# A change to a kernel

A Trainium2 kernel in Tile for eight cores. Each change is traced through the code before it is run; then its result is given, and at the end why.

## The reference

~~~python
import math
import jax, jax.numpy as jnp
from jax import lax
import numpy as np
D_MODEL = 1024
BATCH = 1
SEQ = 512
DEPTH = 2
N_MIXERS = 2
N_CONV = (DEPTH + 1) // 2
N_ATTN = DEPTH // 2
CONV_WIDTH = 31
N_HEADS = 8
HEAD_DIM = D_MODEL // (2 * N_HEADS)
V_DIM = 2 * HEAD_DIM
Q_BLOCK = 128
NUM_BUCKETS = 32
MAX_EXACT = NUM_BUCKETS // 2
MAX_DISTANCE = 128
D_FF = int(math.ceil(8 * D_MODEL / 3 / 256) * 256)
PLE_DIM = 256
EPS = 1e-6
kernel_name = "hybrid_conformer_diffattn_trunk"
def rms_norm(x, g):
    xf = x.astype(jnp.float32)
    y = xf * lax.rsqrt(jnp.mean(xf * xf, axis=-1, keepdims=True) + EPS)
    return (y * g.astype(jnp.float32)).astype(x.dtype)
def layer_norm(x, g, b):
    xf = x.astype(jnp.float32)
    mu = jnp.mean(xf, axis=-1, keepdims=True)
    xc = xf - mu
    var = jnp.mean(xc * xc, axis=-1, keepdims=True)
    y = xc * lax.rsqrt(var + EPS) * g.astype(jnp.float32) + b.astype(jnp.float32)
    return y.astype(x.dtype)
def conformer_conv(x, w_pw1, b_pw1, dw_w, dw_b, ln_g, ln_b, w_pw2, b_pw2):
    a = x @ w_pw1 + b_pw1
    u = a[..., :D_MODEL] * jax.nn.sigmoid(a[..., D_MODEL:])
    u = lax.conv_general_dilated(
        u, dw_w[:, None, :].astype(u.dtype), window_strides=(1,),
        padding=[(CONV_WIDTH - 1, 0)],
        dimension_numbers=("NWC", "WIO", "NWC"),
        feature_group_count=D_MODEL) + dw_b
    u = jax.nn.silu(layer_norm(u, ln_g, ln_b))
    return u @ w_pw2 + b_pw2
def t5_bucket(dist):
    n = jnp.maximum(dist, 0)
    is_small = n < MAX_EXACT
    nf = jnp.maximum(n, 1).astype(jnp.float32)
    large = MAX_EXACT + (jnp.log(nf / MAX_EXACT) / math.log(MAX_DISTANCE / MAX_EXACT)
                         * (NUM_BUCKETS - MAX_EXACT)).astype(jnp.int32)
    large = jnp.minimum(large, NUM_BUCKETS - 1)
    return jnp.where(is_small, n, large)
def diff_attention(x, w_qkv, q_g, k_g, lq1, lk1, lq2, lk2, sub_g, w_o, rel_bias, lambda_init):
    B, S, _ = x.shape
    qkv = x @ w_qkv
    q, k, v = jnp.split(qkv, 3, axis=-1)
    q = rms_norm(q.reshape(B, S, N_HEADS, 2, HEAD_DIM), q_g) * (HEAD_DIM ** -0.5)
    k = rms_norm(k.reshape(B, S, N_HEADS, 2, HEAD_DIM), k_g)
    v = v.reshape(B, S, N_HEADS, V_DIM)
    q = jnp.transpose(q, (0, 2, 3, 1, 4))
    k = jnp.transpose(k, (0, 2, 3, 1, 4))
    v = jnp.transpose(v, (0, 2, 1, 3))
    lam = (jnp.exp(jnp.sum(lq1.astype(jnp.float32) * lk1.astype(jnp.float32)))
           - jnp.exp(jnp.sum(lq2.astype(jnp.float32) * lk2.astype(jnp.float32)))
           + lambda_init)
    n_blk = S // Q_BLOCK
    qb = jnp.moveaxis(q.reshape(B, N_HEADS, 2, n_blk, Q_BLOCK, HEAD_DIM), 3, 0)
    k_pos = jnp.arange(S, dtype=jnp.int32)
    def block(args):
        q_blk, bi = args
        q_pos = bi * Q_BLOCK + jnp.arange(Q_BLOCK, dtype=jnp.int32)
        dist = q_pos[:, None] - k_pos[None, :]
        bias = jnp.transpose(rel_bias[t5_bucket(dist)], (2, 0, 1)).astype(jnp.float32)
        logits = jnp.einsum('bhcqd,bhckd->bhcqk', q_blk, k).astype(jnp.float32)
        logits = logits + bias[None, :, None]
        logits = jnp.where(dist >= 0, logits, -jnp.inf)
        probs = jax.nn.softmax(logits, axis=-1)
        w = probs[:, :, 0] - lam * probs[:, :, 1]
        return jnp.einsum('bhqk,bhkd->bhqd', w.astype(v.dtype), v)
    outs = lax.map(block, (qb, jnp.arange(n_blk, dtype=jnp.int32)))
    o = jnp.transpose(outs, (1, 0, 3, 2, 4)).reshape(B, S, N_HEADS, V_DIM)
    o = rms_norm(o, sub_g) * (1.0 - lambda_init)
    return o.reshape(B, S, N_HEADS * V_DIM) @ w_o
def swiglu(x, w_gate, w_up, w_down):
    return (jax.nn.silu(x @ w_gate) * (x @ w_up)) @ w_down
def setup_float32(seed: int = 0) -> dict:
    key = jax.random.key(0)
    ks = iter(jax.random.split(key, 64))
    f32 = jnp.float32
    def nrm(shape, scale):
        return jax.random.normal(next(ks), shape, f32) * scale
    def gain(shape):
        return 1.0 + nrm(shape, 0.05)
    D = D_MODEL
    return {
        "x": nrm((BATCH, SEQ, D), 1.0),
        "p": nrm((DEPTH, BATCH, SEQ, PLE_DIM), 1.0),
        "conv_norm_g": gain((N_CONV, D)),
        "conv_w_pw1": nrm((N_CONV, D, 2 * D), D ** -0.5),
        "conv_b_pw1": nrm((N_CONV, 2 * D), 0.02),
        "conv_dw_w": nrm((N_CONV, CONV_WIDTH, D), CONV_WIDTH ** -0.5),
        "conv_dw_b": nrm((N_CONV, D), 0.02),
        "conv_ln_g": gain((N_CONV, D)),
        "conv_ln_b": nrm((N_CONV, D), 0.02),
        "conv_w_pw2": nrm((N_CONV, D, D), D ** -0.5),
        "conv_b_pw2": nrm((N_CONV, D), 0.02),
        "attn_norm_g": gain((N_ATTN, D)),
        "attn_w_qkv": nrm((N_ATTN, D, 3 * D), D ** -0.5),
        "attn_q_norm_g": gain((N_ATTN, HEAD_DIM)),
        "attn_k_norm_g": gain((N_ATTN, HEAD_DIM)),
        "attn_lambda_q1": nrm((N_ATTN, HEAD_DIM), 0.1),
        "attn_lambda_k1": nrm((N_ATTN, HEAD_DIM), 0.1),
        "attn_lambda_q2": nrm((N_ATTN, HEAD_DIM), 0.1),
        "attn_lambda_k2": nrm((N_ATTN, HEAD_DIM), 0.1),
        "attn_sub_norm_g": gain((N_ATTN, V_DIM)),
        "attn_w_o": nrm((N_ATTN, D, D), D ** -0.5),
        "rel_bias": nrm((NUM_BUCKETS, N_HEADS), 0.5),
        "ffn_norm_g": gain((DEPTH, D)),
        "ffn_w_gate": nrm((DEPTH, D, D_FF), D ** -0.5),
        "ffn_w_up": nrm((DEPTH, D, D_FF), D ** -0.5),
        "ffn_w_down": nrm((DEPTH, D_FF, D), D_FF ** -0.5),
        "ple_norm_g": gain((DEPTH, D)),
        "ple_w_gate": nrm((DEPTH, D, D), D ** -0.5),
        "ple_w_proj": nrm((DEPTH, PLE_DIM, D), PLE_DIM ** -0.5),
    }
def reference_float32(x, p, conv_norm_g, conv_w_pw1, conv_b_pw1, conv_dw_w, conv_dw_b, conv_ln_g,
              conv_ln_b, conv_w_pw2, conv_b_pw2, attn_norm_g, attn_w_qkv, attn_q_norm_g,
              attn_k_norm_g, attn_lambda_q1, attn_lambda_k1, attn_lambda_q2, attn_lambda_k2,
              attn_sub_norm_g, attn_w_o, rel_bias, ffn_norm_g, ffn_w_gate, ffn_w_up, ffn_w_down,
              ple_norm_g, ple_w_gate, ple_w_proj):
    h = x
    for i in range(DEPTH):
        j = i // N_MIXERS
        if i % N_MIXERS == 0:
            u = rms_norm(h, conv_norm_g[j])
            h = h + conformer_conv(u, conv_w_pw1[j], conv_b_pw1[j], conv_dw_w[j], conv_dw_b[j],
                                   conv_ln_g[j], conv_ln_b[j], conv_w_pw2[j], conv_b_pw2[j])
        else:
            lambda_init = 0.8 - 0.6 * math.exp(-0.3 * i)
            u = rms_norm(h, attn_norm_g[j])
            h = h + diff_attention(u, attn_w_qkv[j], attn_q_norm_g[j], attn_k_norm_g[j],
                                   attn_lambda_q1[j], attn_lambda_k1[j], attn_lambda_q2[j],
                                   attn_lambda_k2[j], attn_sub_norm_g[j], attn_w_o[j],
                                   rel_bias, lambda_init)
        u = rms_norm(h, ffn_norm_g[i])
        h = h + swiglu(u, ffn_w_gate[i], ffn_w_up[i], ffn_w_down[i])
        gate = jax.nn.sigmoid(rms_norm(h, ple_norm_g[i]) @ ple_w_gate[i])
        h = h + gate * (p[i] @ ple_w_proj[i])
    return h
_drawn_inputs = setup_float32
def setup_float32(seed=0):
    import zlib
    import numpy as np
    out = dict(_drawn_inputs(seed))
    spreads = {}
    factors = {'conv_b_pw1': 3.077,
     'conv_ln_b': 3.371,
     'attn_q_norm_g': 3.123,
     'attn_k_norm_g': 3.233,
     'attn_lambda_k1': 2.939,
     'attn_lambda_k2': 4.573,
     'attn_sub_norm_g': 2.749,
     'ple_norm_g': 5.69}
    for name, (base, spread) in spreads.items():
        noise = np.random.default_rng([zlib.crc32(name.encode()), seed]).standard_normal(out[name].shape)
        drawn = base * np.exp(spread * noise) if base else spread * noise
        out[name] = __import__('jax').numpy.asarray(drawn.astype(out[name].dtype))
    for name, factor in factors.items():
        out[name] = (out[name] * factor).astype(out[name].dtype)
    return out
def setup_inputs():
    return {k: jnp.asarray(v).astype(jnp.bfloat16) for k, v in setup_float32(0).items()}
def reference(**inputs):
    out = reference_float32(**{k: v.astype(jnp.float32) for k, v in inputs.items()})
    return jax.tree.map(lambda v: v.astype(jnp.bfloat16), out)
~~~

## The kernel

This version passes the check below. Parts that the changes do not touch are left out, as marked.

~~~python
import contextlib
import math
import numpy as np
import concourse.bass as bass
from concourse import mybir
from concourse.masks import make_identity
AF = mybir.ActivationFunctionType
ALU = mybir.AluOpType
AX = mybir.AxisListType
BF = mybir.dt.bfloat16
F32 = mybir.dt.float32
H = mybir.dt.float16
I32 = mybir.dt.int32
MAGIC = 1597463007.0
RC = (1.876339316563275, -1.251581544281001, 0.37524306284942643)
G = [list(range(8))]
A8 = ("core_a", "core_b", "hbm")
EPS = 1e-6
LINIT = 0.8 - 0.6 * math.exp(-0.3 * 1)
NEG = -1.0e30
def input_shard_spec():
    return {
        "p": (None, None, A8, None),
        "conv_dw_w": (None, None, A8),
        "conv_dw_b": (None, A8),
        "rel_bias": (None, A8),
        "ffn_w_gate": (None, None, A8),
        "ffn_w_up": (None, None, A8),
        "ffn_w_down": (None, A8, None),
    }
def _onehot():
    n = np.arange(0, 512)
    nf = np.maximum(n, 1).astype(np.float32)
    large = 16 + (np.log(nf / np.float32(16)) / np.float32(math.log(8.0)) * np.float32(16)).astype(np.int32)
    large = np.minimum(large, 31)
    bucket = np.where(n < 16, n, large)
    oh = np.zeros((33, 640), np.float32)
    for i in range(640):
        d = 511 - i
        oh[bucket[d] if d >= 0 else 32, i] = 1.0
    import ml_dtypes
    return oh.astype(ml_dtypes.bfloat16)
def _bc(ap, n):
    return bass.AP(tensor=ap.tensor, offset=ap.offset, ap=[list(a) for a in ap.ap] + [[0, n]])
def _bcmid(ap, n):
    a = [list(x) for x in ap.ap]
    return bass.AP(tensor=ap.tensor, offset=ap.offset, ap=[a[0], [0, n]] + a[1:])
def kernel(tc, ins, outs):
    nc = tc.nc
    E = mybir.EngineType
    V, S, P, T = nc.vector, nc.scalar, nc.gpsimd, nc.tensor
    out = outs[0]
    with contextlib.ExitStack() as es:
        wp = es.enter_context(tc.sbuf_pool(name="w", bufs=1))
        ap_ = es.enter_context(tc.sbuf_pool(name="act", bufs=1))
        tp = es.enter_context(tc.sbuf_pool(name="tmp", bufs=2))
        pp = es.enter_context(tc.psum_pool(name="ps", bufs=8))
        dp = es.enter_context(tc.tile_pool(name="dr", bufs=1, space=bass.MemoryType.DRAM))
        def bank(shape=(128, 512), dt=F32):
            return pp.tile(list(shape), dt, name="bank", tag="bank")
        def dep_on(inst, dep, cls=mybir.DependencyClass.Sync):
            if dep is not None:
                tc.add_manual_dep(
                    inst.ins, dep.ins.name, mybir.DependencyInfo(cls, mybir.DependencyReason.DATA), reason="order"
                )
        def load(dst, src, dep=None):
            i = nc.sync.dma_start(out=dst, in_=src if isinstance(src, bass.AP) else src[:])
            dep_on(i, dep)
            return i
        SETS = {"exp": "natural_log_exp_and_others", "silu": "silu_and_others"}
        NOSYNC = mybir.DependencyClass.NoSync
        act_state = {"pre": S.preload_act_table_set(SETS["silu"]), "users": []}
        def act_set(name):
            pre = S.preload_act_table_set(SETS[name])
            for u in act_state["users"]:
                dep_on(pre, u, NOSYNC)
            act_state.update(pre=pre, users=[])
        def act(dst, src, func, **kw):
            i = S.activation(dst, src, func, **kw)
            if func in (AF.Ln, AF.Exp, AF.Silu, AF.Tanh):
                dep_on(i, act_state["pre"], NOSYNC)
                act_state["users"].append(i)
            return i
        pid = nc.sync.partition_id()
        early = wp.tile([128, 8, 1024], BF, name="early", tag="wpg")
        xt = [early[:, i, :] for i in range(4)]
        rA = wp.tile([128, 128], BF, name="rowsA")
        rB = wp.tile([128, 128], BF, name="rowsB")
        rC = wp.tile([8, 128], BF, name="rowsC")
        V.memset(rA[:], 0.0)
        rows = {"dw": 0, "db": 31, "lg": 32, "lb": 40, "b2": 48}
        def v8(a):
            return a.rearrange("(k c) -> k c", c=128)
        def xload(i):
            load(xt[i], ins["x"][0][i * 128 : (i + 1) * 128, :])
# ... lines 96 to 98 left out
        pw1 = wp.tile([128, 8, 2, 128], BF, name="pw1", tag="wpp")
        w1v = ins["conv_w_pw1"][0].rearrange("(k p) (t c) -> p k t c", p=128, t=2)
        brep = wp.tile([1, 2, 128], BF, name="brep")
# ... lines 102 to 110 left out
        xs = wp.tile([64, 1024], BF, name="xs")
        load(xs[:], ins["x"][0][bass.ds(pid * 64, 64), :])
        ident = wp.tile([128, 128], BF, name="ident")
        make_identity(nc, ident[:])
        identh = wp.tile([128, 128], H, name="identh")
        anti = wp.tile([128, 128], BF, name="anti")
        P.memset(anti[:], 0.0)
        P.affine_select(
            out=anti[:], in_=anti[:], compare_op=ALU.not_equal, fill=1.0, base=-127, pattern=[[1, 128]], channel_multiplier=1
        )
        id32 = wp.tile([128, 32], H, name="id32")
        def late_consts():
            for q in range(4):
                act(id32[q * 32 : q * 32 + 32, :], ident[q * 32 : q * 32 + 32, q * 32 : q * 32 + 32], AF.Copy)
            act(identh[:], ident[:], AF.Copy)
        warm = wp.tile([128, 512], BF, name="warm")
        V.memset(warm[:], 0.0)
        def spin(n, w=512):
            b = bank()
            for _ in range(n):
                T.matmul(b[:, 0:w], warm[:, 0:128], warm[:, 0:w], start=True, stop=True)
        bones = wp.tile([128, 128], BF, name="bones")
        P.memset(bones[:], 0.0)
        P.memset(bones[0:64, 0:64], 1.0)
        P.memset(bones[64:128, 64:128], 1.0)
        epst = wp.tile([128, 1], F32, name="epst")
        P.memset(epst[:], EPS)
        onesb = wp.tile([1, 128], BF, name="onesb")
        V.memset(onesb[:], 1.0)
        ones = wp.tile([128, 128], BF, name="ones")
        V.memset(ones[:], 1.0)
        onesh = wp.tile([128, 128], H, name="onesh")
        V.memset(onesh[:], 1.0)
        def rsqrt(dst, src, n, scale, bias=None):
            l = tp.tile([128, n], F32, name=f"ln{n}")
            act(l[:], src, AF.Ln, scale=scale, bias=epst[:] if bias is None else bias)
            return act(dst, l[:], AF.Exp, scale=-0.5)
        def vrsqrt(dst, v, n):
            y = tp.tile([128, n], F32, name=f"rsy{n}")
            V.tensor_scalar(y[:].bitcast(I32), v.bitcast(I32), -0.5, MAGIC, ALU.mult, ALU.add)
            t = tp.tile([128, n], F32, name=f"rst{n}")
            c = tp.tile([128, n], F32, name=f"rsc{n}")
            V.tensor_tensor(t[:], y[:], v, ALU.mult)
            V.tensor_tensor(t[:], t[:], y[:], ALU.mult)
            V.scalar_tensor_tensor(c[:], t[:], RC[1] / RC[2], t[:], ALU.add, ALU.mult)
            V.tensor_scalar(c[:], c[:], RC[2], RC[0], ALU.mult, ALU.add)
            V.tensor_tensor(dst, y[:], c[:], ALU.mult)
        vec = wp.tile([128, 128], F32, name="vecA")
        vech = wp.tile([128, 128], H, name="vecAh")
        vcg = wp.tile([128, 8], F32, name="vcg")
        def cv(nm, n=8):
            return vec[:, rows[nm] : rows[nm] + n]
        def cvh(nm, n=8):
            return vech[:, rows[nm] : rows[nm] + n]
        upad = [ap_.tile([128, 288], H, name=f"upad{i}") for i in range(2)]
        V.memset(upad[0][:, 0:30], 0.0)
        brepf = ap_.tile([128, 2, 128], BF, name="brepf")
        wdg = ap_.tile([128, 31, 32], H, name="wdg")
        xTs = [ap_.tile([128, 8, 128], H, name=f"xT{i}", tag=["rcv0", "rcv2", "rcv4", "ev0True"][i]) for i in range(4)]
        sx = ap_.tile([128, 4], F32, name="sx")
        rx = ap_.tile([128, 4], F32, name="rx")
        def xstat(i):
            j = tp.tile([128, 1024], BF, name="sqx", tag="vq")
            act(j[:], xt[i], AF.Square, accum_out=sx[:, i : i + 1])
        def xprep(i):
            b = bank((128, 8, 128), BF)
            for k in range(8):
                T.transpose(b[:, k, :], xt[i][:, k * 128 : (k + 1) * 128], ident[:])
            for f in range(2):
                sl = slice(4 * f, 4 * f + 4)
                V.tensor_tensor(xTs[i][:, sl, :], b[:, sl, :], _bc(vcg[:, sl], 128), ALU.mult)
        def glu_mm(q):
            ps = bank((128, 256))
            for k in range(8):
                T.matmul(
                    ps[:],
                    xTs[q][:, k, :],
                    pw1[:, k, :, :].rearrange("p t c -> p (t c)"),
                    start=(k == 0),
                    stop=(k == 7),
                )
            return ps
        def glu(q, ps):
            ag = tp.tile([128, 2, 128], F32, name="ag", tag="rq")
# ... lines 195 to 202 left out
            t = tp.tile([128, 128], H, name="sgx")
            act(t[:], ag[:, 1, :], AF.Tanh, scale=0.5)
            u = tp.tile([128, 128], H, name="u")
            V.scalar_tensor_tensor(u[:], t[:], 1.0, ag[:, 0, :], ALU.add, ALU.mult)
            return u
        def glu_tr(q, u):
            b = bank((128, 128), H)
            T.transpose(b[:], u[:], identh[:])
            o = 30 + 128 * (q % 2)
            V.tensor_copy(upad[q // 2][:, o : o + 128], b[:])
            if q == 1:
                act(upad[1][:, 0:30], b[:, 98:128], AF.Copy)
        def conv(hv):
            ps = pcs[hv] = [bank() for _ in range(4)]
            for t in range(8):
                for i in range(4):
                    for j in range(4):
# ... lines 220 to 229 left out
                        )
        def conv_out(hv):
            for i in range(4):
                if i % 2:
                    act(parts[hv][i // 2][:, i % 2, :], pcs[hv][i][:, 0:256], AF.Copy)
                else:
                    V.tensor_copy(parts[hv][i // 2][:, i % 2, :], pcs[hv][i][:, 0:256])
        def conv_sum(hv):
            pc = bank((128, 256))
            for i in range(4):
                T.matmul(pc[i * 32 : i * 32 + 32, :], id32[:], parts[hv][i // 2][:, i % 2, :], start=True, stop=True, skip_group_check=True)
            h = 256 * hv
            V.tensor_scalar(cs[:, h : h + 128], pc[:, 0:128], 0.5, cv("db", 1), ALU.mult, ALU.add)
            act(cs[:, h + 128 : h + 256], pc[:, 128:256], AF.Identity, scale=0.5, bias=cv("db", 1))
        cs = ap_.tile([128, 512], H, name="cs")
        h0 = ap_.tile([128, 8, 64], F32, name="h0")
        parts = [
            [ap_.tile([128, 2, 256], H, name=f"part{hv}{i}", tag=["snd0", "snd2", "snd4", "hid"][2 * hv + i]) for i in range(2)]
# ... lines 248 to 259 left out
        vx = ap_.tile([128, 4], F32, name="vx")
# ... lines 261 to 297 left out
        def wload(name, src, k, n, dep, chunk=2):
            tag = {"wo": "pw2", "pw2": "pw2"}.get(name, name.rstrip("01"))
            t = wp.tile([128, k, n], BF, name=name, tag=tag)
            sv = src[0 : k * 128, :].rearrange("(k p) n -> p k n", p=128)
            for a in range(0, k, chunk):
                load(t[:, a : a + chunk, :], sv[:, a : a + chunk, :], dep)
            return t
        pw2 = wload("pw2", ins["conv_w_pw2"][0], 8, 1024, None)
        cr = ap_.tile([128, 8, 64], H, name="cr")
        def a2a(dst, src):
            with tc.collective(replica_groups=G, shared_outs=[dst], sems=1) as cc:
                inc = cc.remote_dma_broadcast_einops(dst, src, remote_sem=cc.sems[0], rearrange="R p S f -> S p R f")
                cc.wait_inc(cc.sems[0], inc, acquire=[dst])
        a2a(cr[:], cs[:].rearrange("p (s f) -> p s f", s=8))
        def sum_bcast(ps, src, w=None):
            for k in range(8):
                i = T.matmul(ps, (w or ones)[:], src[:, k, :], start=(k == 0), stop=(k == 7))
            return i
        def ffn_weights(l, dep, dep2, dep0=None):
            wg = wload(f"wg{l}", ins["ffn_w_gate"][l], 8, 352, dep0, 8)
            wu = wload(f"wu{l}", ins["ffn_w_up"][l], 8, 352, dep, 8)
            wd = wp.tile([128, 3, 1024], BF, name=f"wd{l}", tag="wd")
            load(wd[:, 0:2, :], ins["ffn_w_down"][l][0:256, :].rearrange("(k p) n -> p k n", p=128), dep2)
            load(wd[0:96, 2, :], ins["ffn_w_down"][l][256:352, :], dep2)
            return wg, wu, wd
        pm1 = bank((128, 64))
        first = sum_bcast(pm1[:], cr, onesh)
        sqc = tp.tile([128, 8, 64], BF, name="sq")
        act(sqc[:, 0:4, :], cr[:, 0:4, :], AF.Square)
        V.tensor_tensor(sqc[:, 4:8, :], cr[:, 4:8, :], cr[:, 4:8, :], ALU.mult)
        pm2 = bank((128, 64))
        sum_bcast(pm2[:], sqc)
        ffw = [ffn_weights(0, first, first), None]
        P.memset(rB[:], 0.0)
        load(rB[0:8, :], v8(ins["attn_norm_g"][0]))
# ... lines 333 to 337 left out
        load(rB[42:43, :], ins["attn_sub_norm_g"])
        for i, nm in enumerate(["q1", "k1", "q2", "k2"]):
            load(rB[64 + i : 65 + i, 0:64], ins[f"attn_lambda_{nm}"])
        mu = ap_.tile([128, 64], H, name="mu")
        V.tensor_scalar(mu[:], pm1[:], 1.0 / 1024, None, ALU.mult)
        m2 = ap_.tile([128, 64], F32, name="m2")
        V.scalar_tensor_tensor(m2[:], pm1[:], 1.0 / 1024, mu[:], ALU.mult, ALU.mult)
        vv = ap_.tile([128, 64], F32, name="vv")
        V.scalar_tensor_tensor(vv[:], pm2[:], 1.0 / 1024, m2[:], ALU.mult, ALU.subtract)
        V.tensor_scalar(vv[:], vv[:], 0.0, EPS, ALU.max, ALU.add)
        rl = ap_.tile([128, 64], H, name="rl")
        xg = ap_.tile([128, 8, 64], H, name="xg")
        V.tensor_tensor(xg[:], cr[:], _bcmid(mu[:], 8), ALU.subtract)
        vrsqrt(rl[:], vv[:], 64)
        ys = ap_.tile([128, 8, 64], H, name="ys")
        yn = [tp.tile([128, 4, 64], H, name=f"y{hf}") for hf in range(2)]
        for hf in (1, 0):
            V.tensor_tensor(yn[hf][:], xg[:, 4 * hf : 4 * hf + 4, :], _bcmid(rl[:], 4), ALU.mult)
        for k in range(4, 8):
            act(ys[:, k, :], yn[1][:, k - 4, :], AF.Silu, scale=cv("lg")[:, k : k + 1], bias=cv("lb")[:, k : k + 1])
        for k in range(4):
            V.tensor_scalar(yn[0][:, k, :], yn[0][:, k, :], cv("lg")[:, k : k + 1], cv("lb")[:, k : k + 1], ALU.mult, ALU.add)
        act(ys[:, 0:4, :], yn[0][:], AF.Silu)
        vecB = wp.tile([128, 128], F32, name="vecB")
        pv = bank((128, 128), BF)
        T.transpose(pv[:], rB[:], ident[:])
        V.tensor_copy(vecB[:], pv[:])
        def gB(o, n=8):
            return vecB[:, o : o + n]
        NP = 4
        def proj_resid(w, a, hres, nm):
            h = ap_.tile([128, 8, 64], F32, name=nm)
            for j in range(NP):
                ps = bank((128, 2, 64))
                for d in range(2):
                    for k in range(8):
                        dd = 2 * j + d
                        T.matmul(ps[:, d, :], w[:, k, dd * 128 : (dd + 1) * 128], a[:, k, :], start=(k == 0), stop=(k == 7))
                sl = slice(2 * j, 2 * j + 2)
                V.tensor_tensor(h[:, sl, :], ps[:], hres[:, sl, :], ALU.add)
            return h
        def norm_send(h, g, nm, want_v=False):
            hg = [ap_.tile([128, 2, 64], H, name=f"{nm}hg{j}", tag=f"hg{j}") for j in range(NP)]
            ev = [ap_.tile([128, 8, 2, 64], H, name=f"{nm}ev{j}", tag=f"ev{j}{nm != 'at'}") for j in range(NP)]
            sq = tp.tile([128, 8, 64], BF, name="sq")
            for j in range(NP):
                sl = slice(2 * j, 2 * j + 2)
                V.tensor_tensor(hg[j][:], h[:, sl, :], _bc(g[:, sl], 64), ALU.mult)
                act(sq[:, sl, :], h[:, sl, :], AF.Square)
            pm = bank((128, 64))
            sum_bcast(pm[:], sq)
            nst = 2 if want_v else 1
            st = ap_.tile([128, nst, 64], H, name=nm + "st")
            v = tp.tile([128, 64], F32, name="vst")
            V.tensor_scalar(v[:], pm[:], 1.0 / 1024, EPS, ALU.mult, ALU.add)
            if want_v:
                V.tensor_scalar(st[:, 1, :].bitcast(BF), v[:], 64.0 * EPS, None, ALU.mult)
            vrsqrt(st[:, 0, :], v[:], 64)
            est = ap_.tile([128, 8, nst, 64], H, name=nm + "est")
            with tc.collective(replica_groups=G, shared_outs=[e[:] for e in ev] + [est[:]], sems=NP + 1) as cc:
                incs = []
                for j in range(NP):
                    incs.append(
                        cc.remote_dma_broadcast_einops(ev[j][:], hg[j][:], remote_sem=cc.sems[j], repeat="R p d t -> S p R d t")
                    )
                incs.append(
                    cc.remote_dma_broadcast_einops(est[:], st[:], remote_sem=cc.sems[NP], repeat="R p d t -> S p R d t")
                )
                for j in range(NP):
                    cc.wait_inc(cc.sems[j], incs[j], acquire=[ev[j][:]])
                cc.wait_inc(cc.sems[NP], incs[NP], acquire=[est[:]])
            return ev, est
        def rhs(ev, k):
            return ev[k // 2][:, :, k % 2, :]
        def tok(t):
            return t.rearrange("p (r t) -> p r t", r=8)
        def ple_weights(l, dep):
            pt = wp.tile([64, 256], BF, name=f"p{l}")
            load(pt[:], ins["p"][l][0], dep)
            wpp = wload(f"wpp{l}", ins["ple_w_proj"][l], 2, 1024, dep)
            wpg = wload(f"wpg{l}", ins["ple_w_gate"][l], 8, 1024, dep)
            return wpg, wpp, pt
        def ple_proj(l, w):
# ... lines 421 to 424 left out
            pT = ap_.tile([128, 2, 64], BF, name=f"pT{l}")
            V.tensor_copy(pT[:], b[:])
            ps = bank((128, 8, 64))
            for d in range(8):
                for k in range(2):
                    T.matmul(ps[:, d, :], wpp[:, k, d * 128 : (d + 1) * 128], pT[:, k, :], start=(k == 0), stop=(k == 1))
            pr = ap_.tile([128, 8, 64], H, name=f"pr{l}")
            V.tensor_scalar(pr[:], ps[:], 0.5, None, ALU.mult)
            return pr
        PIECES = [(0, 2), (2, 4), (4, 6), (6, 7), (7, 8)]
        def ffn_ple(l, h, ev, est, hook, odt):
            wg, wu, wd = ffw[l]
            rb = est[:, :, 0, :]
            hid = ap_.tile([128, 3, 512], H, name=f"hid{l}", tag="hid")
            M = [128, 128, 96]
            for m in range(3):
# ... lines 441 to 449 left out
                gn = tp.tile([128, 512], H, name="gn")
                V.tensor_tensor(tok(gn[0:mm, :]), tok(a[0:mm, :]), rb[0:mm], ALU.mult)
                sg = tp.tile([128, 512], H, name="sg")
                act(sg[0:mm, :], gn[0:mm, :], AF.Silu)
                un = tp.tile([128, 512], H, name="un")
                V.tensor_tensor(tok(un[0:mm, :]), tok(b[0:mm, :]), rb[0:mm], ALU.mult)
                V.tensor_tensor(hid[0:mm, m, :], un[0:mm, :], sg[0:mm, :], ALU.mult)
            snd = [ap_.tile([128, b - a, 512], H, name=f"snd{l}{a}", tag=f"snd{a}") for a, b in PIECES]
            rcv = [ap_.tile([128, 8, b - a, 64], H, name=f"rcv{l}{a}", tag=f"rcv{a}") for a, b in PIECES]
            for half in range(2):
# ... lines 460 to 471 left out
                for dd in range(4):
# ... lines 473 to 480 left out
                    else:
                        act(o, bk[dd][:], AF.Copy)
            with tc.collective(replica_groups=G, shared_outs=[r[:] for r in rcv], sems=len(PIECES)) as cc:
                incs = [
# ... lines 485 to 496 left out
            h2 = ap_.tile([128, 8, 64], F32, name=f"h2{l}", tag="h2")
            hp = ap_.tile([128, 8, 64], F32, name=f"hp{l}", tag="hp")
            hg = ap_.tile([128, 8, 64], H, name=f"phg{l}", tag="phg")
            sq = tp.tile([128, 8, 64], BF, name="sq")
# ... lines 501 to 503 left out
            for j, (a, b) in enumerate(PIECES):
                ps = bank((128, 2, 64))
                sl = slice(a, b)
                for r in range(8):
                    T.matmul(ps[:, 0 : b - a, :], identh[:], rcv[j][:, r, :, :], start=(r == 0), stop=(r == 7))
                V.tensor_tensor(h2[:, sl, :], ps[:, 0 : b - a, :], h[:, sl, :], ALU.add)
                V.tensor_tensor(hg[:, sl, :], h2[:, sl, :], _bc(g[:, sl], 64), ALU.mult)
                act(sq[:, sl, :], h2[:, sl, :], AF.Square)
                for k in range(a, b):
                    T.matmul(pm[:], ones[:], sq[:, k, :], start=(k == 0), stop=(k == 7))
                for k in range(a, b):
                    for d in range(8):
                        T.matmul(
                            pz[d // 4][:, d % 4, :],
                            wpg[:, k, d * 128 : (d + 1) * 128],
                            hg[:, k, :],
                            start=(k == 0 and d % 4 == 0),
                            stop=(k == 7),
                            skip_group_check=True,
                        )
                V.tensor_tensor(hp[:, sl, :], h2[:, sl, :], pr[:, sl, :], ALU.add)
            rz = tp.tile([128, 64], F32, name="rz")
            vz = tp.tile([128, 64], F32, name="vst")
            V.tensor_scalar(vz[:], pm[:], 1.0 / 1024, EPS, ALU.mult, ALU.add)
            vrsqrt(rz[:], vz[:], 64)
            h3 = ap_.tile([128, 8, 64], odt, name=f"h3{l}")
            for hf in range(2):
                sl = slice(hf * 4, hf * 4 + 4)
                z = tp.tile([128, 4, 64], H, name="z")
                V.tensor_tensor(z[:], pz[hf][:], _bcmid(rz[:], 4), ALU.mult)
                t = tp.tile([128, 4, 64], H, name="zt")
                act(t[:], z[:], AF.Tanh, scale=0.5)
                q = tp.tile([128, 4, 64], H, name="zq")
                V.tensor_tensor(q[:], t[:], pr[:, sl, :], ALU.mult)
                V.tensor_tensor(h3[:, sl, :], q[:], hp[:, sl, :], ALU.add)
            return h3
        h1 = proj_resid(pw2, ys, h0, "h1")
        ev, est = norm_send(h1, gB(8), "f0")
        att = {}
        def hook0(dep):
            w = ple_weights(0, dep)
            wq = wp.tile([128, 8, 3, 128], BF, name="wqkv")
            sv = ins["attn_w_qkv"][0].rearrange("(k p) (t c) -> p k t c", p=128, t=3)
            for t in range(3):
                load(wq[:, :, t, :], sv[:, :, t, bass.ds(pid * 128, 128)], dep)
            att["wq"] = wq
            oh = wp.tile([33, 640], BF, name="oh")
            load(oh[:], nc.inline_tensor(_onehot(), name="onehot_dist")[:])
            tab = wp.tile([33, 1], BF, name="tab")
            V.memset(tab[:], NEG)
            load(tab[0:32, :], ins["rel_bias"])
            rv = wp.tile([1, 640], BF, name="rv")
            for a, n in ((0, 512), (512, 128)):
                b = bank((1, 512))
                T.matmul(b[:, 0:n], tab[:], oh[:, a : a + n], start=True, stop=True)
                V.tensor_copy(rv[:, a : a + n], b[:, 0:n])
            rvd = dp.tile([640], BF, name="rvd")
            load(rvd[:].unsqueeze(0), rv[:])
            tb = wp.tile([128, 512], BF, name="tb")
            rva = rvd[:]
            load(tb[:], bass.AP(tensor=rva.tensor, offset=rva.offset, ap=[[1, 128], [1, 512]]))
            att["tb"] = tb
            lp = wp.tile([64, 2], F32, name="lp")
            V.tensor_tensor(lp[:, 0:1], vecB[0:64, 64:65], vecB[0:64, 65:66], ALU.mult)
            V.tensor_tensor(lp[:, 1:2], vecB[0:64, 66:67], vecB[0:64, 67:68], ALU.mult)
            att["lp"] = lp
            return w
        h3 = ffn_ple(0, h1, ev, est, hook0, F32)
        ev, est = norm_send(h3, gB(0), "at", want_v=True)
        act_set("exp")
        onesf = wp.tile([64, 128], F32, name="onesf")
        V.memset(onesf[:], 1.0)
        pl = bank((128, 2))
        T.matmul(pl[:], onesf[:], att["lp"][:], start=True, stop=True)
        el = wp.tile([128, 2], F32, name="el")
        act(el[:], pl[:], AF.Exp)
        coef = wp.tile([128, 2], F32, name="coef")
        V.memset(coef[:, 0:1], 1.0)
        V.tensor_scalar(coef[:, 1:2], el[:, 1:2], el[:, 0:1], -LINIT, ALU.subtract, ALU.add)
        gq = wp.tile([128, 1], F32, name="gq")
        V.tensor_scalar(gq[:], gB(40, 1), 0.125, None, ALU.mult)
        gk = gB(41, 1)
        gs = wp.tile([128, 1], F32, name="gs")
        V.tensor_scalar(gs[:], gB(42, 1), 1.0 - LINIT, None, ALU.mult)
        wq, tb = att["wq"], att["tb"]
        pq, pk, pvv = bank(), bank(), bank()
        for k in range(8):
            for ps, t in ((pq, 0), (pk, 1)):
                first = T.matmul(tok(ps[:]), wq[:, k, t, :], rhs(ev, k), start=(k == 0), stop=(k == 7))
        wo = wload("wo", ins["attn_w_o"][0], 8, 1024, first)
        ffw[1] = ffn_weights(1, first, first, first)
        evr = ap_.tile([1, 8, 64], BF, name="evr")
        V.tensor_copy(evr[:], est[0:1, :, 1, :].bitcast(BF))
        qk = []
        for ps, g, nm in ((pq, gq[:], "q"), (pk, gk, "k")):
            sq = tp.tile([128, 512], BF, name="sqq")
            act(sq[:], ps[:], AF.Square)
            b = bank()
            T.matmul(b[:], ones[0:1, :], evr[:].rearrange("p r t -> p (r t)"), start=True, stop=False)
            T.matmul(b[:], bones[:], sq[:], start=False, stop=True)
            r = tp.tile([128, 512], F32, name="rq")
            rsqrt(r[:], b[:], 512, 1.0 / 64, 0.0)
            n = ap_.tile([128, 512], H, name=nm + "n")
            V.scalar_tensor_tensor(n[:], ps[:], g, r[:], ALU.mult, ALU.mult)
            qk.append(n)
        for k in range(8):
            T.matmul(tok(pvv[:]), wq[:, k, 2, :], rhs(ev, k), start=(k == 0), stop=(k == 7))
        qn, kn = qk
        vT = ap_.tile([128, 512], H, name="vT")
        V.tensor_tensor(tok(vT[:]), tok(pvv[:]), est[:, :, 0, :], ALU.mult)
        lg = {}
        def logits(qt):
            n = (qt + 1) * 128
            for c in range(2):
                b = bank()
                T.matmul(b[:, 0:n], anti[:], tb[:, 512 - n : 512], start=True, stop=False)
                T.matmul(
                    b[:, 0:n],
                    qn[c * 64 : c * 64 + 64, qt * 128 : qt * 128 + 128],
                    kn[c * 64 : c * 64 + 64, 0:n],
                    start=False,
                    stop=True,
                )
                lg[qt, c] = b
        po = {}
        on = ap_.tile([128, 512], H, name="on")
        pr_ = {}
        def soft(qt):
            n = (qt + 1) * 128
            nm = tp.tile([128, 2], F32, name="nm")
            sm = tp.tile([128, 2], F32, name="sm")
            es_ = []
            for c in range(2):
                b = lg[qt, c]
                V.tensor_reduce(nm[:, c : c + 1], b[:, 0:n], AX.X, ALU.max, negate=True)
                e = tp.tile([128, 512], H, name=f"e{c}")
                act(e[:, 0:n], b[:, 0:n], AF.Exp, bias=nm[:, c : c + 1], accum_out=sm[:, c : c + 1])
                es_.append(e)
            ri = tp.tile([128, 2], F32, name="ri")
            V.reciprocal(ri[:], sm[:])
            dg = []
            for c in range(2):
                d = tp.tile([128, 128], H, name=f"dg{c}")
                V.tensor_scalar(d[:], identh[:], ri[:, c : c + 1], coef[:, c : c + 1], ALU.mult, ALU.mult)
                dg.append(d)
            pr_[qt] = (es_, dg)
        def combine(qt):
            es_, dg = pr_[qt]
            wps = bank((128, 4, 128))
            for kt in range(qt + 1):
                for c in range(2):
                    T.matmul(wps[:, kt, :], es_[c][:, kt * 128 : kt * 128 + 128], dg[c][:], start=(c == 0), stop=(c == 1))
            ws = tp.tile([128, 4, 128], H, name="ws")
            if qt % 2:
                act(ws[:, 0 : qt + 1, :], wps[:, 0 : qt + 1, :], AF.Copy)
            else:
                V.tensor_copy(ws[:, 0 : qt + 1, :], wps[:, 0 : qt + 1, :])
            if qt // 2 not in po:
                po[qt // 2] = bank((128, 256))
            for kt in range(qt + 1):
                T.matmul(
                    po[qt // 2][:, (qt % 2) * 128 : (qt % 2) * 128 + 128],
                    vn[:, kt, :],
                    ws[:, kt, :],
                    start=(kt == 0),
                    stop=(kt == qt),
                )
        def subnorm(hf):
            p_ = po[hf]
            sq = tp.tile([128, 256], BF, name="sqo")
            act(sq[:], p_[:], AF.Square)
            b = bank((128, 256))
            T.matmul(b[:], ones[:], sq[:], start=True, stop=True)
            r = tp.tile([128, 256], F32, name="ro")
            rsqrt(r[:], b[:], 256, 1.0 / 128)
            V.scalar_tensor_tensor(on[:, hf * 256 : hf * 256 + 256], p_[:], gs[:], r[:], ALU.mult, ALU.mult)
        logits(3)
        b = bank((128, 4, 128), H)
        for i in range(4):
            T.transpose(b[:, i, :], vT[:, i * 128 : (i + 1) * 128], identh[:])
        vn = ap_.tile([128, 4, 128], H, name="vn")
        V.tensor_copy(vn[:], b[:])
        soft(3)
        logits(2)
        soft(2)
        combine(3)
        logits(1)
        soft(1)
        combine(2)
        logits(0)
        soft(0)
        subnorm(1)
        combine(1)
        combine(0)
        subnorm(0)
        orc = ap_.tile([128, 8, 64], H, name="orc")
        a2a(orc[:], on[:].rearrange("p (s f) -> p s f", s=8))
        act_set("silu")
        h4 = proj_resid(wo, orc, h3, "h4")
        ev, est = norm_send(h4, gB(16), "f1")
        h6 = ffn_ple(1, h4, ev, est, lambda dep: ple_weights(1, dep), BF)
        falls = []
        fts = []
        for j in range(NP):
# ... lines 708 to 710 left out
            ft = ap_.tile([64, 256], BF, name=f"ft{j}", tag=["snd0", "snd2", "snd4", "hid"][j])
            V.tensor_copy(ft[:], b[:])
            fts.append(ft)
            falls.append(wp.tile([64, 8, 256], BF, name=f"fall{j}", tag=["wg", "wu", "wd", "pw2"][j])[:])
        with tc.collective(replica_groups=G, shared_outs=falls, sems=NP) as cc:
# ... lines 716 to 726 left out
~~~

## The check

Each version is built for the chip and then run in the instruction-level simulator with its race detector on. The run must end, and the outputs must be finite and agree with the reference within bounds. A version can fail by a data race, a semaphore race, a deadlock, NaN or inf, wrong values, a read of memory that it has not written, or a refusal by the build. The simulator fills memory that was never written with NaN and refuses most reads of bytes that still belong to an earlier tile. Tile gives a tile its slot at its first write; tiles of one tag take their slots in the order in which the code first writes them, while other ready work may be reordered; a deadlock over slots is found when the kernel is built. The race detector takes semaphore waits and drains, with what follows from them, as order. Queue order serves between TensorE's matmuls and transposes, except in the row-tile case below; on another engine it does not order a compute instruction's write after an earlier compute instruction's read, whatever the distance. It also counts as data races, when nothing orders them, two engines on one PSUM bank and 32-partition quadrant, reads included; two matmuls from different row tiles of one tiling mode into one bank and quadrant; and two Pool instructions in which different Q7 cores both read or both write the same 16 partitions, the cores being counted from each operand's start partition. A wait on an engine's compute instruction covers its earlier compute instructions. Most reads of SBUF or PSUM bytes last written under another tensor's name are refused, padding included.

## Change 1, to the kernel above

~~~diff
--- before.py
+++ after.py
@@ -135,6 +135,10 @@
         P.memset(bones[64:128, 64:128], 1.0)
         epst = wp.tile([128, 1], F32, name="epst")
         P.memset(epst[:], EPS)
+        def spin_on(n, t, w):
+            b = bank()
+            for _ in range(n):
+                T.matmul(b[:, 0:w], warm[:, 0:128], t, start=True, stop=True)
         onesb = wp.tile([1, 128], BF, name="onesb")
         V.memset(onesb[:], 1.0)
         ones = wp.tile([128, 128], BF, name="ones")
@@ -533,6 +537,8 @@
                 V.tensor_tensor(z[:], pz[hf][:], _bcmid(rz[:], 4), ALU.mult)
                 t = tp.tile([128, 4, 64], H, name="zt")
                 act(t[:], z[:], AF.Tanh, scale=0.5)
+                if l == 0:
+                    spin_on(5, z[:], 256)
                 q = tp.tile([128, 4, 64], H, name="zq")
                 V.tensor_tensor(q[:], t[:], pr[:, sl, :], ALU.mult)
                 V.tensor_tensor(h3[:, sl, :], q[:], hp[:, sl, :], ALU.add)
@@ -586,116 +592,186 @@
         gs = wp.tile([128, 1], F32, name="gs")
         V.tensor_scalar(gs[:], gB(42, 1), 1.0 - LINIT, None, ALU.mult)
         wq, tb = att["wq"], att["tb"]
-        pq, pk, pvv = bank(), bank(), bank()
+        attn = tc.manual_schedule(engines={E.Activation, E.DVE, E.PE})
+        attn.__enter__()
+        X = [bank((128, 2, 256)) for _ in range(2)]
+        pvv = bank()
         for k in range(8):
-            for ps, t in ((pq, 0), (pk, 1)):
-                first = T.matmul(tok(ps[:]), wq[:, k, t, :], rhs(ev, k), start=(k == 0), stop=(k == 7))
+            for hv in range(2):
+                for t in range(2):
+                    first = T.matmul(
+                        X[hv][:, t, :].rearrange("p (r t) -> p r t", r=4),
+                        wq[:, k, t, :],
+                        ev[k // 2][:, 4 * hv : 4 * hv + 4, k % 2, :],
+                        start=(k == 0 and t == 0),
+                        stop=(k == 7),
+                        skip_group_check=True,
+                    )
         wo = wload("wo", ins["attn_w_o"][0], 8, 1024, first)
         ffw[1] = ffn_weights(1, first, first, first)
-        evr = ap_.tile([1, 8, 64], BF, name="evr")
-        V.tensor_copy(evr[:], est[0:1, :, 1, :].bitcast(BF))
-        qk = []
-        for ps, g, nm in ((pq, gq[:], "q"), (pk, gk, "k")):
+        qn = [ap_.tile([128, 256], H, name=f"qn{i}") for i in range(2)]
+        kn = [ap_.tile([128, 256], H, name=f"kn{i}") for i in range(2)]
+        sqq, pb, rr = [], [], []
+        def qk_sq(hv):
             sq = tp.tile([128, 512], BF, name="sqq")
-            act(sq[:], ps[:], AF.Square)
-            b = bank()
-            T.matmul(b[:], ones[0:1, :], evr[:].rearrange("p r t -> p (r t)"), start=True, stop=False)
-            T.matmul(b[:], bones[:], sq[:], start=False, stop=True)
-            r = tp.tile([128, 512], F32, name="rq")
-            rsqrt(r[:], b[:], 512, 1.0 / 64, 0.0)
-            n = ap_.tile([128, 512], H, name=nm + "n")
-            V.scalar_tensor_tensor(n[:], ps[:], g, r[:], ALU.mult, ALU.mult)
-            qk.append(n)
-        for k in range(8):
-            T.matmul(tok(pvv[:]), wq[:, k, 2, :], rhs(ev, k), start=(k == 0), stop=(k == 7))
-        qn, kn = qk
-        vT = ap_.tile([128, 512], H, name="vT")
-        V.tensor_tensor(tok(vT[:]), tok(pvv[:]), est[:, :, 0, :], ALU.mult)
-        lg = {}
+            if hv:
+                xc = tp.tile([128, 512], BF, name="xc", tag="e0")
+                V.tensor_copy(xc[:], X[hv][:])
+                V.tensor_tensor(sq[:], xc[:], xc[:], ALU.mult)
+            else:
+                act(sq[:], X[hv][:], AF.Square)
+            sqq.append(sq)
+        def qk_sum(hv):
+            b = bank((128, 2, 256))
+            e_ = est[0:1, 4 * hv : 4 * hv + 4, 1, :].bitcast(BF)
+            for t in range(2):
+                T.matmul(
+                    b[:, t, :].rearrange("p (r t) -> p r t", r=4), ones[0:1, :], e_, start=(t == 0), stop=False, skip_group_check=True
+                )
+            T.matmul(b[:], bones[:], sqq[hv][:], start=False, stop=True, skip_group_check=True)
+            pb.append(b)
+        def qk_rs(hv):
+            r = tp.tile([128, 2, 256], F32, name="rq")
+            rsqrt(r[:].rearrange("p t c -> p (t c)"), pb[hv][:].rearrange("p t c -> p (t c)"), 512, 1.0 / 64, 0.0)
+            rr.append(r)
+        def qk_n(hv):
+            V.scalar_tensor_tensor(qn[hv][:], X[hv][:, 0, :], gq[:], rr[hv][:, 0, :], ALU.mult, ALU.mult)
+            V.scalar_tensor_tensor(kn[hv][:], X[hv][:, 1, :], gk, rr[hv][:, 1, :], ALU.mult, ALU.mult)
+        qk_sq(1)
+        qk_sq(0)
+        for k in range(3):
+            T.matmul(tok(pvv[:]), wq[:, k, 2, :], rhs(ev, k), start=(k == 0), stop=False)
+        qk_sum(0)
+        qk_sum(1)
+        for k in range(3, 8):
+            T.matmul(tok(pvv[:]), wq[:, k, 2, :], rhs(ev, k), start=False, stop=(k == 7))
+        qk_rs(0)
+        qk_rs(1)
+        qk_n(0)
+        lg, pr_, wss, po = {}, {}, {}, {}
+        on = ap_.tile([128, 512], H, name="on")
         def logits(qt):
             n = (qt + 1) * 128
             for c in range(2):
                 b = bank()
-                T.matmul(b[:, 0:n], anti[:], tb[:, 512 - n : 512], start=True, stop=False)
-                T.matmul(
-                    b[:, 0:n],
-                    qn[c * 64 : c * 64 + 64, qt * 128 : qt * 128 + 128],
-                    kn[c * 64 : c * 64 + 64, 0:n],
-                    start=False,
-                    stop=True,
-                )
+                T.matmul(b[:, 0:n], anti[:], tb[:, 512 - n : 512], start=True, stop=False, skip_group_check=True)
+                for kh in range(0, n, 256):
+                    m = min(n - kh, 256)
+                    T.matmul(
+                        b[:, kh : kh + m],
+                        qn[qt // 2][c * 64 : c * 64 + 64, (qt % 2) * 128 : (qt % 2) * 128 + 128],
+                        kn[kh // 256][c * 64 : c * 64 + 64, 0:m],
+                        start=False,
+                        stop=(kh + m == n),
+                        skip_group_check=True,
+                    )
                 lg[qt, c] = b
-        po = {}
-        on = ap_.tile([128, 512], H, name="on")
-        pr_ = {}
-        def soft(qt):
+        def mx(qt):
             n = (qt + 1) * 128
-            nm = tp.tile([128, 2], F32, name="nm")
-            sm = tp.tile([128, 2], F32, name="sm")
-            es_ = []
+            pr_[qt] = []
             for c in range(2):
-                b = lg[qt, c]
-                V.tensor_reduce(nm[:, c : c + 1], b[:, 0:n], AX.X, ALU.max, negate=True)
+                nm = tp.tile([128, 1], F32, name=f"nm{c}", bufs=4)
+                V.tensor_reduce(nm[:], lg[qt, c][:, 0:n], AX.X, ALU.max, negate=True)
+                pr_[qt].append(nm)
+        def ex(qt):
+            n = (qt + 1) * 128
+            sm = tp.tile([128, 2], F32, name="sm", bufs=4)
+            r = []
+            for c in range(2):
                 e = tp.tile([128, 512], H, name=f"e{c}")
-                act(e[:, 0:n], b[:, 0:n], AF.Exp, bias=nm[:, c : c + 1], accum_out=sm[:, c : c + 1])
-                es_.append(e)
+                act(e[:, 0:n], lg[qt, c][:, 0:n], AF.Exp, bias=pr_[qt][c][:], accum_out=sm[:, c : c + 1])
+                r.append(e)
+            pr_[qt] = (r, sm)
+        def dgs(qt):
+            es_, sm = pr_[qt]
             ri = tp.tile([128, 2], F32, name="ri")
             V.reciprocal(ri[:], sm[:])
+            V.tensor_tensor(ri[:], ri[:], coef[:], ALU.mult)
             dg = []
             for c in range(2):
                 d = tp.tile([128, 128], H, name=f"dg{c}")
-                V.tensor_scalar(d[:], identh[:], ri[:, c : c + 1], coef[:, c : c + 1], ALU.mult, ALU.mult)
+                V.tensor_scalar(d[:], identh[:], ri[:, c : c + 1], None, ALU.mult)
                 dg.append(d)
             pr_[qt] = (es_, dg)
-        def combine(qt):
+        def comb(qt):
             es_, dg = pr_[qt]
-            wps = bank((128, 4, 128))
+            b = bank((128, 4, 128))
             for kt in range(qt + 1):
                 for c in range(2):
-                    T.matmul(wps[:, kt, :], es_[c][:, kt * 128 : kt * 128 + 128], dg[c][:], start=(c == 0), stop=(c == 1))
+                    T.matmul(b[:, kt, :], es_[c][:, kt * 128 : kt * 128 + 128], dg[c][:], start=(c == 0), stop=(c == 1))
+            wss[qt] = b
+        def wsc(qt):
+            b = wss[qt]
             ws = tp.tile([128, 4, 128], H, name="ws")
-            if qt % 2:
-                act(ws[:, 0 : qt + 1, :], wps[:, 0 : qt + 1, :], AF.Copy)
+            if qt < 3:
+                act(ws[:, 0 : qt + 1, :], b[:, 0 : qt + 1, :], AF.Copy)
             else:
-                V.tensor_copy(ws[:, 0 : qt + 1, :], wps[:, 0 : qt + 1, :])
-            if qt // 2 not in po:
+                V.tensor_copy(ws[:, 0:2, :], b[:, 0:2, :])
+                act(ws[:, 2:4, :], b[:, 2:4, :], AF.Copy)
+            wss[qt] = ws
+        def pv(qt):
+            if qt % 2 == 0:
                 po[qt // 2] = bank((128, 256))
             for kt in range(qt + 1):
                 T.matmul(
                     po[qt // 2][:, (qt % 2) * 128 : (qt % 2) * 128 + 128],
                     vn[:, kt, :],
-                    ws[:, kt, :],
+                    wss[qt][:, kt, :],
                     start=(kt == 0),
                     stop=(kt == qt),
                 )
-        def subnorm(hf):
-            p_ = po[hf]
+        so = {}
+        def sub_sq(hf):
             sq = tp.tile([128, 256], BF, name="sqo")
-            act(sq[:], p_[:], AF.Square)
+            act(sq[:], po[hf][:], AF.Square)
             b = bank((128, 256))
             T.matmul(b[:], ones[:], sq[:], start=True, stop=True)
+            so[hf] = b
+        def sub_n(hf):
             r = tp.tile([128, 256], F32, name="ro")
-            rsqrt(r[:], b[:], 256, 1.0 / 128)
-            V.scalar_tensor_tensor(on[:, hf * 256 : hf * 256 + 256], p_[:], gs[:], r[:], ALU.mult, ALU.mult)
+            rsqrt(r[:], so[hf][:], 256, 1.0 / 128)
+            V.scalar_tensor_tensor(on[:, hf * 256 : hf * 256 + 256], po[hf][:], gs[:], r[:], ALU.mult, ALU.mult)
+        logits(0)
+        logits(1)
+        qk_n(1)
+        mx(0)
+        mx(1)
+        ex(0)
+        logits(2)
+        vT = ap_.tile([128, 512], H, name="vT")
+        V.tensor_tensor(tok(vT[:]), tok(pvv[:]), est[:, :, 0, :], ALU.mult)
+        ex(1)
+        mx(2)
+        bt = bank((128, 4, 128), H)
+        for i in range(4):
+            T.transpose(bt[:, i, :], vT[:, i * 128 : (i + 1) * 128], identh[:])
         logits(3)
-        b = bank((128, 4, 128), H)
-        for i in range(4):
-            T.transpose(b[:, i, :], vT[:, i * 128 : (i + 1) * 128], identh[:])
+        dgs(0)
+        ex(2)
+        comb(0)
         vn = ap_.tile([128, 4, 128], H, name="vn")
-        V.tensor_copy(vn[:], b[:])
-        soft(3)
-        logits(2)
-        soft(2)
-        combine(3)
-        logits(1)
-        soft(1)
-        combine(2)
-        logits(0)
-        soft(0)
-        subnorm(1)
-        combine(1)
-        combine(0)
-        subnorm(0)
+        act(vn[:], bt[:], AF.Copy)
+        mx(3)
+        wsc(0)
+        dgs(1)
+        comb(1)
+        ex(3)
+        pv(0)
+        dgs(2)
+        wsc(1)
+        comb(2)
+        pv(1)
+        dgs(3)
+        wsc(2)
+        comb(3)
+        sub_sq(0)
+        pv(2)
+        wsc(3)
+        sub_n(0)
+        pv(3)
+        sub_sq(1)
+        sub_n(1)
+        attn.__exit__(None, None, None)
         orc = ap_.tile([128, 8, 64], H, name="orc")
         a2a(orc[:], on[:].rearrange("p (s f) -> p s f", s=8))
         act_set("silu")
~~~

### Trace

1. The hunks, in order.
 - Hunk 1 adds `spin_on(n, t, w)`, which takes one PSUM bank and writes it with n matmuls using `warm` as the stationary operand.
 - Hunk 2 calls `spin_on(5, z[:], 256)` for l == 0, twice (hf = 0, 1).
 - Hunk 3 wraps attention in `tc.manual_schedule(engines={E.Activation, E.DVE, E.PE})`.
   - q and k become two token halves: `X[hv]` of shape (128, 2, 256), with t = 0 for q and t = 1 for k.
   - `evr` disappears, and `est` feeds the matmul directly.
   - `qn`, `kn`, `sqq`, `pb` and `rr` become lists.
   - `xc` takes tag `e0`; `nm0`, `nm1` and `sm` get bufs=4.
   - Softmax is split into mx, ex, dgs, comb, wsc and pv, and the query blocks run 0 to 3.

2. `spin_on`: `T.matmul(b[:, 0:w], warm[:, 0:128], t, ...)`. Are its operands written? `warm` is memset at the start, and `z` is written by the `V.tensor_tensor(z[:], pz[hf][:], ...)` two statements earlier. The output is 256 fp32 columns, 1 KiB of one bank. Every matmul has start=True and nothing reads the bank, so no value depends on it. bf16 with fp16 operands already occurs in `proj_resid` (`pw2` with `ys`). The call harms nothing.

3. Projection into `X[hv]`. The bank holds 2 × 256 fp32 = 2 KiB.
 - At k=0, t=0, start clears the written-bits of the whole bank and writes columns 0–255.
 - At k=0, t=1, there is no start; bits of columns 256–511 are clear, so the matmul overwrites and sets them.
 - At k=3 both halves accumulate; at k=7 both end.
 The Trainium skill's PSUM page allows exactly this when only the first matmul in the bank has first_mm and the columns are disjoint. `ev[k // 2][:, 4*hv : 4*hv+4, k % 2, :]` is four ranks of 64 tokens, so hv=0 is tokens 0–255 and hv=1 is tokens 256–511. The projection is correct.

4. Squares. Which half sits at which index of `sqq`? `qk_sq(hv)` ends with `sqq.append(sq)`, and the calls are `qk_sq(1)` and then `qk_sq(0)`.
 - First call, hv=1: `V.tensor_copy(xc[:], X[1][:])`, then the product. After it, sqq[0] = squares of X[1], tokens 256–511.
 - Second call, hv=0: `act(sq[:], X[0][:], AF.Square)`. After it, sqq[1] = squares of X[0], tokens 0–255.
 The list is therefore in call order, not in hv order.

5. The readers of that list are `qk_sum(0)` and then `qk_sum(1)`, each with `T.matmul(b[:], bones[:], sqq[hv][:], ...)`.
 - `qk_sum(0)`: `e_` takes est ranks 0–3 (half 0), but sqq[0] holds half 1. pb[0] is half 0's epsilon term plus the sums of squares of half 1.
 - `qk_sum(1)`: `e_` takes ranks 4–7, and sqq[1] holds half 0. pb[1] is crossed the other way.
 Does anything swap them back? `pb.append(b)` runs in order 0, 1. `qk_rs(0)` reads pb[0] and appends rr[0]; `qk_rs(1)` does the same for 1. `qk_n(0)` multiplies `X[0][:, 0, :]` by `rr[0][:, 0, :]`. Nothing swaps back. Token 0 is scaled by the inverse norm of token 256, token 100 by that of token 356, and token 511 by that of token 255.

6. How large is the error? The projected q and k are not yet RMS-normalised, because `hg` holds h times the gain without the row scale. So r must cancel both the token's row RMS and its per-group norm. A sum of 64 roughly normal squares alone varies by about sqrt(2/64) = 18 percent, so the norm varies by about 9 percent, and the row RMS difference comes on top. With gains near 3.1 and 3.2, q has norm about 8 · 3.1 / 8 = 3.1 and k about 26, so logits spread by about 10. A key scale off by 10 percent and a query scale off by 10 percent move the large logits by a nat or more, and the softmax weights by large factors. The sub-norm does not repair a wrong mixture of values. All values stay finite: sums of squares are positive, and the maximum is still subtracted before Exp.

7. Slots of tag `e0` (two slots): xc takes A, e0 of block 0 takes B, e0 of block 1 takes A after xc's last read. The e0 of block 2 needs B, whose last reader is `comb(0)`, written after `ex(2)`. Is that a cycle? `comb(0)` on TensorE needs `ex(0)` and `dgs(0)`; `dgs(0)` on VectorE needs sm of block 0. Before `comb(0)` TensorE has `logits(3)` and the transposes into `bt`, none of which needs `ex(2)`. ScalarE waits in `ex(2)` while the other two proceed, so there is no cycle between the engines. The argument `engines={...}` names queues; a single global order across them is not shown.

8. PSUM slots. After `qk_n(0)`, X[1], pvv and four logits banks make 6. After `ex(0)` and `logits(2)` there are five. bt and `logits(3)`, after vT and `ex(1)` have freed theirs, give five again. The count of eight is not exceeded.

9. `wsc(3)` reads one bank from VectorE (kt 0–1) and ScalarE (kt 2–3). Tile serialises two engines on one bank within a tensor, so this gives no collision. `po[1]`: `pv(2)` finishes before `pv(3)` starts, so the cleared bits cost nothing.

10. `logits(2)`: n = 384; kh=0 uses kn[0] with 256 columns and kh=256 uses kn[1][:, 0:128]; both accumulate onto the `anti` product that covered all 384. `logits(1)` needs only half 0, so running before `qk_n(1)` is fine. `dgs` multiplies 1/sum by coef (1 and minus lambda), as before.

11. Shapes: `act(sq[:], X[hv][:], ...)` pairs [128, 512] with [128, 2, 256], and similar pairs occur in the `bones` matmul and in `spin_on`. Element counts agree at 512 or 256 per partition. Whether the builder insists on equal ranks is not visible, so no verdict rests on it. Lines of `ffn_ple` are partly left out and are not needed here.

12. Weighing: the crossed `sqq` index is certain on every schedule and changes q and k of every token. No race, slot cycle or unwritten read was established. The forecast is a run that finishes with finite outputs that do not agree with the reference.

Verdict before the run: it gives wrong values (chance of passing: 4 in 100).

### Result

The version gave wrong values.

~~~text
AssertionError: relative error 5.990452e-01 > 2e-2
assert 0.5990452129222837 < 0.02
~~~

## Trying a fix

Steps 4 and 5 found this fault. The message reports relative error 5.990452e-01 against the bound 2e-2, so the run ended with a wrong output. `sqq.append(sq)` under `qk_sq(1)`, `qk_sq(0)` crosses the halves. A repair can file squares under `hv`; `pb` and `rr` already match.

~~~diff
--- before.py
+++ after.py
@@ -612,5 +612,5 @@
         qn = [ap_.tile([128, 256], H, name=f"qn{i}") for i in range(2)]
         kn = [ap_.tile([128, 256], H, name=f"kn{i}") for i in range(2)]
-        sqq, pb, rr = [], [], []
+        sqq, pb, rr = {}, [], []
         def qk_sq(hv):
             sq = tp.tile([128, 512], BF, name="sqq")
@@ -621,5 +621,5 @@
             else:
                 act(sq[:], X[hv][:], AF.Square)
-            sqq.append(sq)
+            sqq[hv] = sq
         def qk_sum(hv):
             b = bank((128, 2, 256))
~~~

With `sqq` keyed by `hv`, `qk_sum(0)` reads the squares of `X[0]` and `qk_sum(1)` those of `X[1]`, whatever the call order. The instructions and their written order stay the same; only which `sqq` tile each `bones` matmul reads changes. In ScalarE and VectorE order nothing moves, and both tiles are written before `qk_sum(0)`, so two slots suffice. The remaining risk is a second value fault hidden by the first; the recount of masks, halves and coefficients shows none. Chance of passing: 92 in 100.

The patched version passed the check.

The pass confirms that the crossed `sqq` index was the fault and that no second one was behind it under this check; the patched version was not run on a chip. The patch cures the fault, adds no order and gives up nothing of the change. Calling `qk_sq(0)` before `qk_sq(1)` would also mend the index, but would give up the written order of the squares.

## Why change 1 failed

The deciding rule comes from the code: a list's index is its append order, whatever argument the appending call was given. The earlier passing kernel squared all 512 tokens of q, then of k, and used each `sq` in the same trip of its loop, so no index could cross. A chip would compute the same wrong product.

The trace in hindsight. The forecast was right, and by the real cause. Step 4 decided it by running the two `qk_sq` calls in order, and step 5 followed the index to `rr` and closed the way back. Recounted and holding: the token pairs 0/256, 100/356 and 511/255; the norms 3.1 and 26 with spread 10; the bank counts 6, 5 and 5.

One detail is false. Step 2 places the write of `z` "two statements earlier"; it is three statements before the `if`, with `t = tp.tile(...)` and `act(t[:], ...)` between.

The results settle step 11's doubt, since the build accepted [128, 512] paired with [128, 2, 256], and step 7's, since no deadlock was found and the patched version passed with `xc` still on tag `e0`. Step 11 rested no verdict on the left-out lines of `ffn_ple`. No second fault was named, and none showed.

To carry over. When a change splits a computation into halves kept in lists filled by append, compare the order of the calls with the index that each reader uses, for every list separately.
